# A change to a kernel

A Trainium2 kernel in raw Bass. Each change is traced through the code before it is run; then its result is given, and at the end why.

## The inputs

From the reference program:

~~~python
D_MODEL = 1024
BATCH = 1
SEQ = 256
DEPTH = 1
N_FOX_HEADS = 8
FOX_HEAD_DIM = 64
FOX_WIDTH = N_FOX_HEADS * FOX_HEAD_DIM
N_DIFF_HEADS = 4
DIFF_QK_DIM = 64
DIFF_V_DIM = 2 * DIFF_QK_DIM
DIFF_QK_WIDTH = N_DIFF_HEADS * 2 * DIFF_QK_DIM
DIFF_WIDTH = N_DIFF_HEADS * DIFF_V_DIM
MIX_WIDTH = FOX_WIDTH + DIFF_WIDTH
IN_SIZES = (FOX_WIDTH, FOX_WIDTH, FOX_WIDTH, N_FOX_HEADS,
            DIFF_QK_WIDTH, DIFF_QK_WIDTH, DIFF_WIDTH)
IN_WIDTH = sum(IN_SIZES)
IN_SPLITS = tuple(int(v) for v in np.cumsum(IN_SIZES)[:-1])
ROPE_THETA = 500000.0
ROPE_DIM = DIFF_QK_DIM // 4
D_FF = 2816
FFN_RESIDUAL_WEIGHT = 0.5
Q_BLOCK = 128
RMS_EPS = 1e-6
HG_HEADS = 8
HG_DK = 128
HG_DV = 128
HG_WIDTH = HG_HEADS * HG_DK
HG_CHUNK = 64
AT_HEADS = 8
AT_DH = 128
AT_WIDTH = AT_HEADS * AT_DH
MOBA_BLOCK = 256
MOBA_TOPK = 3
Q_CHUNK = 16
REL_BUCKETS = 32
REL_MAX_DIST = 128
D_FF_2 = -(-8 * D_MODEL // (3 * 256)) * 256
N_BRANCH = 2
NORM_EPS = 1e-6
IN_COLS = sum(IN_SIZES_2)
def setup_inputs(seed=0):
    out = dict(first_inputs(seed))
    for name, value in second_inputs(seed + 1).items():
        if name != "x":
            out[name + "_2"] = value
    return out
def setup_inputs(seed=0):
    import zlib
    import numpy as np
    out = dict(_drawn_inputs(seed))
    spreads = {}
    factors = {'ffn1_post_g': 3.858,
     'mix_post_g': 3.547,
     'fox_forget_b': 8.0,
     'diff_lambda_q1': 8.0,
     'diff_subln_g': 4.626,
     'ffn2_pre_g': 5.476,
     'ffn2_post_g': 7.928,
     'attn_norm_g_2': 5.625,
     'hg_out_norm_g_2': 8.0,
     'q_norm_g_2': 8.0,
     'k_norm_g_2': 8.0,
     'rel_bias_table_2': 5.003,
     'ffn_norm_g_2': 5.363}
    for name, (base, spread) in spreads.items():
        noise = np.random.default_rng([zlib.crc32(name.encode()), seed]).standard_normal(out[name].shape)
        drawn = base * np.exp(spread * noise) if base else spread * noise
        out[name] = __import__('jax').numpy.asarray(drawn.astype(out[name].dtype))
    for name, factor in factors.items():
        out[name] = (out[name] * factor).astype(out[name].dtype)
    return out
~~~

## The kernel

This version passes the check below. Parts that the changes do not touch are left out, as marked.

~~~python
from contextlib import ExitStack
import numpy as np
import concourse.bass as bass
from concourse import mybir
F32 = mybir.dt.float32
F32R = mybir.dt.float32r
BF16 = mybir.dt.bfloat16
U8 = mybir.dt.uint8
ALU = mybir.AluOpType
ACT = mybir.ActivationFunctionType
AX = mybir.AxisListType.X
P = 128
S = 256
TT = S // P
D = 1024
KT = D // P
D_FF = 2816
FC = 256
NC = D_FF // FC
BLK = 512
RING = 3
PIECE = 2048
EPS = 1e-6
LAM_INIT = 0.2
ROPE_THETA = 500000.0
# ... lines 26 to 35 left out
PROJ = 9 * 1024
# ... lines 37 to 50 left out
FILLS = [BY_HALF if u in (T_WOUT, T_WOUT2) else BY_TILE for u in range(9)]
C_ID, C_TRI, C_ONES, C_MASK, C_COS, C_SIN = 0, 128, 256, 384, 512, 528
# ... lines 53 to 58 left out
G_TURN, G_QG, G_KG, G_GAM, G_END = 0, 72, 73, 74, 90
def constants():
# ... lines 61 to 66 left out
    inv = np.float32(ROPE_THETA) ** (-np.arange(0, 16, 2, dtype=np.float32) / np.float32(16))
# ... lines 68 to 84 left out
def build(nc, x_d, wg_d, wu_d, wd_d, win_d, wout_d, win2_d, whg_d, wat_d, wout2_d,
          fixed_d, rows_d, post_d, rel_d, level_d, hot_d, out_d, row_d, skew_d):
    with ExitStack() as ctx:
        def sb(name, shape, dt=F32):
            return ctx.enter_context(nc.sbuf_tensor(name, shape, dt))
        def sem(name):
            return ctx.enter_context(nc.semaphore(name))
        x = sb("x", [P, TT, D])
        raw = sb("raw", [P, RING, PIECE])
        whi = sb("whi", [P, RING, PIECE], F32R)
        wlo = sb("wlo", [P, RING, PIECE], F32R)
        act_hi = sb("act_hi", [P, KT, S], F32R)
        act_lo = sb("act_lo", [P, KT, S], F32R)
        rows = sb("rows", [P, R_END])
        fixed = sb("fixed", [P, C_END + G_END])
        cst, cols = fixed[:, 0:C_END], fixed[:, C_END:C_END + G_END]
        level = sb("level", [P, len(LEVELS), P], U8)
        hot = sb("hot", [REL_BUCKETS, S])
        rel = sb("rel", [REL_BUCKETS, 8])
        id16 = sb("id16", [P, P], BF16)
        mask16 = sb("mask16", [P, P], BF16)
        xs = sb("xs", [P, TT, D])
        tmp = sb("tmp", [P, 2, BLK])
        junk = sb("junk", [P, D], BF16)
        post = sb("post", [P, D])
        with nc.sbuf_tensor("proj_rounded", [P, TT, PROJ], F32R) as proj_rounded:
            pass
        proj = sb("proj", [P, TT, PROJ])
        fgw = sb("fgw", [P, KT, 8])
        fgw_hi = sb("fgw_hi", [P, KT, 8], F32R)
        fgw_lo = sb("fgw_lo", [P, KT, 8], F32R)
        lf = sb("lf", [P, 5, TT, 8])
        lb = sb("lb", [P, 8, 8])
        lam = sb("lam", [P, 8])
        sums = sb("sums", [P, 60])
# ... lines 120 to 125 stand in the diff
        den = sb("den", [P, 4])
# ... lines 127 to 132 stand in the diff
        q_sb = sb("att_q", [P, 2, S])
        k_sb = sb("att_k", [P, 2, S])
        e_sb = sb("att_e", [P, 2, 3 * P])
        pT_sb = sb("att_pT", [P, 2, 3 * P])
        dec_sb = sb("att_dec", [P, 2, 3 * P])
        qd_sb = dec_sb[:, :, :].rearrange("p a n -> p (a n)")[:, 0:2 * S].rearrange("p (a n) -> p a n", a=2)
        acc = ctx.enter_context(nc.psum_tensor("acc", [P, TT, 2, BLK], F32))
        gu = ctx.enter_context(nc.psum_tensor("gu", [P, TT, BLK], F32))
        tp = ctx.enter_context(nc.psum_tensor("tp", [P, 2, BLK], F32))
        def block_banks(g):
            b = g - 6
            if b < 6:
                return [gu, acc[:, 0, :, :], acc[:, 1, :, :], tp, acc[:, 0, :, :], tp][g] if b < 0 else \
                    [gu, acc[:, 0, :, :], acc[:, 1, :, :]][b % 3]
            return [gu, tp][b % 2] if b < 14 else [acc[:, 0, :, :], tp][b % 2]
        FORMER = {4: 1, 5: 3, 9: 6, 10: 7, 11: 8, 12: 9, 14: 12, 15: 13, 16: 14, 17: 15, 18: 16, 19: 17, 21: 19, 22: 20, 23: 21}
        def heads(ap, n):
            return ap.rearrange("p (h n) -> p h n", h=n)
        idn = cst[:, C_ID:C_ID + P]
        tri = cst[:, C_TRI:C_TRI + P]
        ones = cst[:, C_ONES:C_ONES + P]
        x_in = [sem(f"x_in{t}") for t in range(TT)]
        head_in, bias_parts_in, tail_in = sem("head_in"), sem("bias_parts_in"), sem("tail_in")
        raw_in = [sem(f"raw_in{s}") for s in range(RING)]
        hi_ready, lo_ready, piece_used = sem("hi_ready"), sem("lo_ready"), sem("piece_used")
        row_product, row_copied, row_padded = sem("row_product"), sem("row_copied"), sem("row_padded")
        row_out, rows_spread, bias_in, post_in = sem("row_out"), sem("rows_spread"), sem("bias_in"), sem("post_in")
        dve_setup, act_setup = sem("dve_setup"), sem("act_setup")
        src_ready, turn_full, turn_scaled = sem("src_ready"), sem("turn_full"), sem("turn_scaled")
        act_hi_ready, act_lo_ready = sem("act_hi_ready"), sem("act_lo_ready")
# ... lines 163 to 168 stand in the diff
        gate_rows, gate_copied = sem("gate_rows"), sem("gate_copied")
        gate_product, gate_abs, gate_log = sem("gate_product"), sem("gate_abs"), sem("gate_log")
        log_f_ready, decay_sum, aug_ready, padded = (
            sem("log_f_ready"), sem("decay_sum"), sem("aug_ready"), sem("padded"))
        lb_in, lb_exp, lam_in, lam_exp = sem("lb_in"), sem("lb_exp"), sem("lam_in"), sem("lam_exp")
        roped, moba_normed = sem("roped"), sem("moba_normed")
        qkT_full, qT_ready, kT_ready = sem("qkT_full"), sem("qT_ready"), sem("kT_ready")
        scores_done, logits_ready = sem("scores_done"), sem("logits_ready")
        max_found, nmax_ready, exp_done = sem("max_found"), sem("nmax_ready"), sem("exp_done")
        rden_ready, lam_scaled, other_scaled = sem("rden_ready"), sem("lam_scaled"), sem("other_scaled")
        pT_full, pT_a, pT_d, pv_done, o_out = sem("pT_full"), sem("pT_a"), sem("pT_d"), sem("pv_done"), sem("o_out")
        hg_sig, hg_turned, hg_q_turned, hg_f, hg_q0 = (
            sem("hg_sig"), sem("hg_turned"), sem("hg_q_turned"), sem("hg_f"), sem("hg_q0"))
        hg_q, hg_k, hg_tot, hg_prod, hg_copied = (
            sem("hg_q"), sem("hg_k"), sem("hg_tot"), sem("hg_prod"), sem("hg_copied"))
        hg_cross, hg_o, hg_gate, hg_out = sem("hg_cross"), sem("hg_o"), sem("hg_gate"), sem("hg_out")
        merge_gates, merged = sem("merge_gates"), sem("merged")
        out_in = sem("out_in")
        block = ctx.enter_context(nc.Block())
        def landed(k, r):
            return 32 * (k // RING + 1) + 32 * r
        turned = acc[:, 1, :, :]
        def late(p):
            return (tp if p in (5, 7) else gu)[:, 0, :]
        def early(p):
            return (tp if p in (5, 7) else gu)[:, 1, 0:S]
        def o_bank(p):
            return acc[:, 0, p % 2, :] if 4 <= p < 8 else gu[:, 0, :]
# ... lines 197 to 210 left out
        def win_place(b, t):
            if b < 2:
                return heads(proj[:, t, b * 8 * AUG:(b + 1) * 8 * AUG], 8)[:, :, 0:64]
            return proj[:, t, FV + (b - 2) * BLK:FV + (b - 1) * BLK]
        def fill_bank(u, i):
            if u == T_WOUT and i < 2:
                return acc[:, 0, i, :]
            return {T_WHG: acc[:, 1, :, :], T_WAT: gu, T_WOUT2: gu}.get(u, tp)[:, i % 2, :]
        def turned_place(u, t, h):
            if u in (T_WHG, T_WOUT2):
                return [heads(proj_rounded[:, t, col + h * BLK:col + (h + 1) * BLK], 4) for col in (HF, HG)]
            return [a[:, 4 * h:4 * h + 4, t * P:(t + 1) * P] for a in (act_hi, act_lo)]
# ... lines 223 to 228 stand in the diff
        norms = []
        for name in ("pre0", "post0", "pre1", "diff", "post1", "pre2", "post2", "pre3", "moba_q", "moba_k", "hg",
                     "pre4"):
            if name == "diff":
                norms.append((name, 0, 2, 8, 1 / 128))
            elif name in ("moba_q", "moba_k"):
                norms += [(name, t, (26 if name == "moba_q" else 42) + 8 * t, 8, 1 / 128) for t in range(TT)]
            else:
                norms += [(name, t, 10 + 8 * t, 8, 1 / 128) if name == "hg" else
                          (name, t, t + (POST if name[:4] == "post" else 0), 1, 1 / D) for t in range(TT)]
        def norm_n(name, t=0):
            return [(m, a) for m, a, *_ in norms].index((name, t)) + 1
# ... lines 241 to 245 left out
        def tot_of(n, t):
# ... lines 247 to 250 left out
            at = 512 - (1024 >> (n - 1))
            return post[:, t * 512 + at:t * 512 + at + (1024 >> n)]
        @block.sync
        def _(sp):
            def load(k, r, parts):
                if k >= RING:
                    sp.wait_ge(lo_ready, k - RING + 1 + 3 * r)
                for dst, src in parts:
                    sp.dma_start(dst, src).then_inc(raw_in[k % RING], 16)
            def gate_up(f, k, r, c, j):
                dst = raw[:, k % RING, :].rearrange("p (k n) -> p k n", k=4)
                load(k, r, [(dst[:, :, w * FC:(w + 1) * FC],
                             m.rearrange("(k p) n -> p k n", p=P)[:, 4 * j:4 * j + 4, bass.ds(c * FC, FC)])
                            for w, m in enumerate((wg_d[f], wu_d[f]))])
            def down(f, k, r, c):
                dst = raw[:, k % RING, :].rearrange("p (k n) -> p k n", k=2)
                load(k, r, [(dst[:, w, :], wd_d[f][bass.ds(c * FC + w * P, P), :]) for w in range(2)])
# ... lines 268 to 280 left out
            def wide(w, k, r, col, j):
                dst = raw[:, k % RING, :].rearrange("p (k n) -> p k n", k=4)
                src = w.rearrange("(k p) n -> p k n", p=P)
                load(k, r, [(dst[:, 2 * a:2 * a + 2, :], src[:, 4 * j + 2 * a:4 * j + 2 * a + 2, bass.ds(col, BLK)])
                            for a in range(2)])
# ... lines 286 to 292 left out
            def post_gain(m):
                if m:
                    sp.wait_ge(x_ready, TT * m)
                else:
                    sp.wait_ge(dve_setup, 1)
                sp.dma_start(post[:, :], post_d[m:m + 1, :].to_broadcast([P, D])).then_inc(post_in, 16)
# ... lines 299 to 312 left out
            for t in range(TT):
                sp.wait_ge(x_ready, 4 * TT + t + 1)
# ... lines 315 to 317 left out
        def _(pe):
# ... lines 319 to 322 left out
            def half(k, r, banks, j, t, u=None, tiles=range(4)):
                if t == 0 and tiles[0] == 0:
                    pe.wait_ge(lo_ready, k + 1 + 3 * r)
                w_hi = whi[:, k % RING, :].rearrange("p (k n) -> p k n", k=4)
                w_lo = wlo[:, k % RING, :].rearrange("p (k n) -> p k n", k=4)
                for a in tiles:
                    f = 4 * j + a
                    hi, lo = (place[:, a, :] for place in turned_place(u, t, j))
                    mm = three(banks[:, t, :], hi, lo,
                               w_hi[:, a, :], w_lo[:, a, :], start=(f == 0), stop=(f == KT - 1))
                if t and tiles[-1] == 3:
                    mm.then_inc(piece_used, 1)
                return mm
            def wide(k, r, banks, j):
                half(k, r, banks, j, 0)
                half(k, r, banks, j, 1)
# ... lines 339 to 347 left out
            def fill(u, i, src):
# ... lines 349 to 352 left out
                for a in range(4):
                    mm = pe.transpose(fill_bank(u, i)[:, a * P:(a + 1) * P], src(t, 4 * h + a), idn)
# ... lines 355 to 360 left out
            def turn_x(u, t):
                if u == T_FFN1:
                    pe.wait_ge(x_in[t], 16)
                else:
                    pe.wait_ge(x_ready, TT * X_TURNS.index(u) - TT + t + 1)
                fills(u, lambda t, k: x[:, t, k * P:(k + 1) * P], 2 * t, 2 * t + 1)
            def start_block(u, n0, banks, meanwhile=lambda: None):
                turn_x(u, 0)
                meanwhile()
                filled(u, 1)
                half(n0, 0, banks, 0, 0)
                turn_x(u, 1)
                filled(u, 2)
                mm = half(n0 + 1, 0, banks, 1, 0)
                if u in (T_FFN1, T_FFN2, T_FFN3):
                    mm.then_inc(gu_first, 1)
                filled(u, 3)
                half(n0, 0, banks, 0, 1)
                filled(u, 4)
                half(n0 + 1, 0, banks, 1, 1)
            def from_proj(col):
# ... lines 382 to 421 stand in the diff
                step(n0 + 2, 0, 1, True)
# ... lines 423 to 445 stand in the diff
                for n in range(2):
                    for h in range(1 if kind == 1 else 2):
                        for t in range(TT):
                            if kind == 0:
                                src = proj[:, t, ((FQ, FK)[n] + (2 * i + h) * AUG):((FQ, FK)[n] + (2 * i + h + 1) * AUG)]
                            else:
                                col = (DQ, DK)[n] + i * P if kind == 1 else (AQ, AK)[n] + i * S + h * P
                                src = proj[:, t, col:col + P]
                            mm = pe.transpose(turned[0:src.shape[1], n, h * S + t * P:h * S + (t + 1) * P], src, idn)
                mm.then_inc(qkT_full, 1)
            def scores(p):
# ... lines 457 to 462 left out
                for h in range(2):
                    q = (qd_sb if kind == 1 else q_sb)[0:rows_used, h, :]
                    k = k_sb[0:rows_used, 0 if kind == 1 else h, :]
                    lt, el = late(p)[:, h * S:(h + 1) * S], early(p)[:, h * P:(h + 1) * P]
                    mm = pe.matmul(lt, q[:, P:S], k, start=True, stop=kind == 2)
                    if kind < 2:
                        mm = pe.matmul(lt[:, P:S], id16[:, :], mask16[:, :], start=False, stop=True)
# ... lines 470 to 575 left out
            def bias_rows():
                pe.wait_ge(bias_parts_in, 16 * 2)
                pe.matmul(acc[0:8, 0, 0, 0:S], rel[:, :], hot[:, :], start=True, stop=True).then_inc(row_product, 1)
# ... lines 579 to 582 left out
            for f in range(KT):
                hi, lo = act_hi[:, f, :], act_lo[:, f, :]
# ... lines 585 to 599 left out
            pe.matmul(tp[:, 1, 8:16], tri, f[1], start=False, stop=True).then_inc(decay_sum, 1)
# ... lines 601 to 623 left out
            for t in range(TT):
                for b in range(2):
                    mm = half(N_WOUT + 2 + b, 0, acc[:, :, b, :], 1, t)
                if t == 0:
                    mm.then_inc(acc_first, 1)
# ... lines 629 to 701 left out
            for t in range(TT):
                for b in range(2):
                    mm = half(N_WOUT2 + 2 + b, 0, acc[:, :, b, :], 1, t, T_WOUT2)
                if t == 0:
                    mm.then_inc(acc_first, 1)
# ... lines 707 to 709 left out
        def _(act):
            def hi(k, r=0):
                act.wait_ge(raw_in[k % RING], landed(k, r))
                if k >= RING:
                    act.wait_ge(piece_used, k - RING + 1 + 3 * r)
                act.activation(whi[:, k % RING, :], raw[:, k % RING, :], ACT.Copy).then_inc(hi_ready, 1)
            def fills(u, *which):
                if u in TURN_AFTER:
                    act.wait_ge(piece_used, TURN_AFTER[u])
# ... lines 719 to 723 left out
            def x_sums(m, t):
                if m:
                    act.wait_ge(x_ready, TT * (m - 1) + t + 1)
                else:
                    act.wait_ge(x_in[t], 16)
                if m or t:
                    act.wait_ge(row_sums, row_n(f"pre{m}", t) - 1)
                act.activation(junk[:, :], x[:, t, :], ACT.Square, accum_out=sums[:, t:t + 1]).then_inc(row_sums, 1)
            def acc_ready(j, t):
                if t == 0:
                    act.wait_ge(acc_first, j + 1)
                else:
                    act.wait_ge(piece_used, ACC_AFTER[j])
            def acc_sums(m, t):
                acc_ready(m, t)
                act.wait_ge(row_sums, row_n(f"post{m}", t) - 1)
                act.activation(junk[:, :], acc[:, t, :, :].rearrange("p b n -> p (b n)"), ACT.Square,
                               accum_out=sums[:, POST + t:POST + t + 1]).then_inc(row_sums, 1)
            def norms_between(m, u, n1):
                if m in (0, 1, 2):
                    acc_sums(m, 0)
                hi(n1 + 1)
                if m in (0, 1, 2):
                    acc_sums(m, 1)
                fills(u, 0, 1)
                x_sums(m + 1, 0)
                hi(n1 + 2)
                fills(u, 2, 3)
# ... lines 752 to 803 stand in the diff
                act.activation(dst, heads(src, 8) if len(dst.shape) == 3 else src, ACT.Copy, scale=rstd[:, 0:1])\
                   .then_inc(evac_a, 1)
            def block_out(n0, g0, h):
                j = h // 2
                if h % 2 and j % 2:
                    b = j // 2
                    evac(g0 + b, n0 + j + 1, win_place(b, 0) if g0 == 0 else proj[:, 0, b * BLK:(b + 1) * BLK])
            def next_hi(n0, g0, h):
                if h % 2:
                    hi(n0 + h // 2 + RING)
            def after(n0, g0, h):
                block_out(n0, g0, h)
                next_hi(n0, g0, h)
            def q_out(p):
                act.wait_ge(qkT_full, p + 1)
                if p // 4 == 1:
                    act.activation(qd_sb[0:64, 0, :], turned[0:64, 0, 0:S], ACT.Copy, scale=FOX_SCALE)
                    act.activation(qd_sb[64:P, 1, :], turned[64:P, 0, 0:S], ACT.Copy, scale=FOX_SCALE).then_inc(qT_ready, 1)
                else:
                    r = AUG if p < 4 else P
                    act.activation(q_sb[0:r, :, :], heads(turned[0:r, 0, :], 2), ACT.Copy,
                                   scale=FOX_SCALE if p < 4 else cols[:, G_QG:G_QG + 1]).then_inc(qT_ready, 1)
            def exps(p):
# ... lines 827 to 831 left out
                for h in range(2):
# ... lines 833 to 836 left out
                    last = act.activation(e_sb[:, h, S:3 * P], el, ACT.Exp, bias=nmx[:, n + 2 + h:n + 3 + h],
                                          accum_out=den[:, 2 + h:3 + h])
                last.then_inc(exp_done, 1)
            def weights_out(p):
# ... lines 841 to 843 left out
                act.activation(pT_sb[:, 0, :], turned[:, 0, 0:3 * P], ACT.Copy).then_inc(pT_a, 1)
# ... lines 845 to 889 left out
            act.activation(proj[0:8, 0, 0:S], acc[0:8, 0, 0, 0:S], ACT.Copy).then_inc(row_copied, 1)
# ... lines 891 to 894 left out
            act.activation(fgw_hi[:, :, :], fgw[:, :, :], ACT.Copy).then_inc(act_setup, 1)
            ffn(0, N_FFN1)
            act.wait_ge(row_out, 16)
            act.dma_start(skew_d.rearrange("(p h n) -> p h n", p=P, h=8),
                          row_d.rearrange("(o h) n -> o h n", o=1).to_broadcast([P, 8, TOEP])).then_inc(rows_spread, 16)
            hi(N_WIN)
            norms_between(0, T_WIN, N_WIN)
            act.wait_ge(rstd_ready, norm_n("pre1", 0))
# ... lines 903 to 931 left out
            act.wait_ge(rstd_ready, norm_n("pre3", 0))
# ... lines 933 to 940 left out
            for t in range(TT):
                act.activation(xs[:, t, :], proj[:, t, HF:HF + D], ACT.Sigmoid)
                act.activation(proj[:, t, HF:HF + D], proj[:, t, HF:HF + D], ACT.Sigmoid, scale=-1.0)
                act.activation(proj[:, t, HQ:HQ + D], proj[:, t, HQ:HQ + D], ACT.Copy, scale=HG_SCALE).then_inc(hg_sig, 1)
# ... lines 945 to 1010 left out
        def _(pool):
            steps = [0]
            def link(ins):
                steps[0] += 1
                ins.then_inc(pool_step, 1)
                pool.wait_ge(pool_step, steps[0])
            def norm(name, tile=None):
                for m, t, col, n, inv in norms:
                    if m != name or tile not in (None, t):
                        continue
                    if name[:2] in ("pr", "po"):
# ... lines 1022 to 1030 stand in the diff
                ins = pool.tensor_tensor(wlo[:, k % RING, s], raw[:, k % RING, s], whi[:, k % RING, s].bitcast(F32),
                                         ALU.subtract)
                if b:
                    ins.then_inc(lo_ready, 1)
                else:
                    link(ins)
            def norms_between(m, n1):
                if m < 3:
                    norm(f"post{m}", 0)
                pool.wait_ge(lo_ready, n1 + 1)
                rest_of(n1 + 1, 0)
                if m < 3:
                    norm(f"post{m}", 1)
                rest_of(n1 + 1, 1)
                norm(f"pre{m + 1}")
            link(pool.memset(mhalf[:, :], -0.5))
# ... lines 1047 to 1051 left out
            pool.dma_start(rows[:, :], rows_d.to_broadcast([P, R_END])).then_inc(tail_in, 16)
            pool.dma_start(post[:, 0:len(LEVELS) * P], level_d).then_inc(tail_in, 16)
            norm("pre0")
# ... lines 1055 to 1070 left out
            pool.wait_ge(lo_ready, N_WOUT + 2)
# ... lines 1072 to 1076 left out
            for n in range(2, len(LEVELS) + 2):
# ... lines 1078 to 1080 left out
                for t in range(TT if n <= len(LEVELS) else 1):
# ... lines 1082 to 1085 left out
                    pool.tensor_tensor(k, k, tot.to_broadcast([P, D // (2 * m), m]), ALU.mult).then_inc(hg_k, 1)
            norm("moba_k")
            for t in range(TT):
                v = heads(proj[:, t, AK:AK + D], 8)
                ins = pool.tensor_tensor(v, v, per(rstd[:, 42 + 8 * t:50 + 8 * t], P), ALU.mult)
# ... lines 1091 to 1100 left out
        def _(dve):
            steps = [0]
            def link(ins):
                steps[0] += 1
                ins.then_inc(dve_step, 1)
                dve.wait_ge(dve_step, steps[0])
            def lo(k, r=0):
                dve.wait_ge(hi_ready, k + 1 + 3 * r)
                dve.tensor_tensor(wlo[:, k % RING, :], raw[:, k % RING, :], whi[:, k % RING, :].bitcast(F32),
                                  ALU.subtract).then_inc(lo_ready, 1)
            def fills(u, *which):
                for first in which[::2]:
                    for i in (first, first + 1):
# ... lines 1114 to 1117 left out
                        at = G_TURN + 8 * u + 4 * FILLS[u][i][1]
                        dve.tensor_tensor(heads(tmp[:, f % 2, :], 4), heads(fill_bank(u, i), 4),
                                          per(cols[:, at:at + 4], P), ALU.mult).then_inc(turn_scaled, 1)
                    for i in (first, first + 1):
                        f = turn_n(u) + i
                        dve.wait_ge(act_hi_ready, f + 1)
                        hi, rest = turned_place(u, *FILLS[u][i])
                        dve.tensor_tensor(rest, heads(tmp[:, f % 2, :], 4), hi.bitcast(F32), ALU.subtract)\
                           .then_inc(act_lo_ready, 1)
            def postnorm(m, t):
                dve.wait_ge(rstd_ready, norm_n(f"post{m}", t))
                if t:
                    dve.wait_ge(piece_used, ACC_AFTER[m])
                else:
# ... lines 1132 to 1138 stand in the diff
            def residual(j, t):
                if t == 0:
# ... lines 1141 to 1148 stand in the diff
                fills(u, 0, 1)
                step(m, 1)
                fills(u, 2, 3)
                dve.wait_ge(lo_ready, n1 + 2)
# ... lines 1153 to 1189 stand in the diff
                dve.tensor_scalar(dst, heads(src, 8) if len(dst.shape) == 3 else src, rstd[:, 1:2], None, ALU.mult)\
                   .then_inc(evac_d, 1)
            def block_out(n0, g0, h):
                j = h // 2
                if h % 2 and j % 2:
                    b = j // 2
                    evac(g0 + b, n0 + j + 1, win_place(b, 1) if g0 == 0 else proj[:, 1, b * BLK:(b + 1) * BLK])
            def next_lo(n0, g0, h):
                j = h // 2
                if h % 2:
                    lo(n0 + j + RING)
            def after(n0, g0, h):
                block_out(n0, g0, h)
                next_lo(n0, g0, h)
            def k_out(p):
                dve.wait_ge(qkT_full, p + 1)
                if p // 4 == 1:
                    dve.tensor_copy(k_sb[:, 0, :], turned[:, 1, 0:S]).then_inc(kT_ready, 1)
                elif p < 4:
                    dve.tensor_copy(k_sb[0:AUG, :, :], heads(turned[0:AUG, 1, :], 2)).then_inc(kT_ready, 1)
                else:
                    dve.tensor_scalar(k_sb[:, :, :], heads(turned[:, 1, :], 2), cols[:, G_KG:G_KG + 1], None, ALU.mult)\
                       .then_inc(kT_ready, 1)
            def maxima(p):
                dve.wait_ge(scores_done, p + 1)
                lt, el = heads(late(p), 2), heads(early(p), 2)
                if p >= 8:
# ... lines 1217 to 1223 left out
                    dve.scalar_tensor_tensor(out=dst[:, :, S:3 * P], in0=el, scalar=MOBA_SCALE, in1=b[1],
                                             op0=ALU.mult, op1=ALU.add).then_inc(logits_ready, 1)
# ... lines 1226 to 1246 left out
            def output(p):
# ... lines 1248 to 1258 left out
                for t in range(TT):
                    for h in range(1 if kind == 1 else 2):
                        r = rden[:, n + (0 if t else 2) + h:n + (0 if t else 2) + h + 1]
                        col = (MIX + i * P + 64 * h, MIX + BLK + i * P, AQ + i * S + h * P)[kind]
                        if kind == 1:
                            ins = dve.scalar_tensor_tensor(out=proj[:, t, col:col + P], in0=o[0][t], scalar=r,
# ... lines 1265 to 1308 left out
            dve.memset(proj[0:8, 0, S:TOEP], MASKED).then_inc(row_padded, 1)
# ... lines 1310 to 1320 left out
            dve.tensor_tensor(fgw_lo[:, :, :], fgw[:, :, :], fgw_hi[:, :, :].bitcast(F32), ALU.subtract).then_inc(dve_setup, 1)
# ... lines 1322 to 1326 left out
            dve.wait_ge(rstd_ready, norm_n("pre1", 1))
# ... lines 1328 to 1331 left out
            dve.tensor_copy(tmp[0:8, 1, 0:S], tp[0:8, 0, 0:S]).then_inc(gate_copied, 1)
            g0, g1 = cols[:, G_GAM:G_GAM + 8], cols[:, G_GAM + 8:G_GAM + 16]
            link(dve.tensor_tensor(lb[:, 0, :], g0, g1, ALU.max))
            dve.tensor_tensor(lb[:, 1, :], g0, lb[:, 0, :], ALU.subtract)
            dve.tensor_tensor(lb[:, 2, :], g1, lb[:, 0, :], ALU.subtract).then_inc(lb_in, 1)
# ... lines 1337 to 1342 left out
            for t in range(TT):
                ins = dve.scalar_tensor_tensor(out=lf[:, 0, t, :], in0=tp[:, 0, 8 * t:8 * t + 8], scalar=rstd[:, t:t + 1],
# ... lines 1345 to 1357 left out
            dve.scalar_tensor_tensor(out=lf[:, 4, :, :], in0=lf[:, 0, :, :], scalar=0.0, in1=lf[:, 3, :, :],
                                     op0=ALU.min, op1=ALU.subtract).then_inc(log_f_ready, 1)
# ... lines 1360 to 1377 left out
            dve.wait_ge(rstd_ready, norm_n("diff"))
            for t in range(TT):
                d = heads(proj[:, t, MIX + BLK:MIX + 2 * BLK], 4)
                dve.tensor_tensor(d, d, per(rstd[:, 2 + 4 * t:6 + 4 * t], P), ALU.mult).then_inc(src_ready, 1)
            fills(T_WOUT, 2, 3)
            dve.wait_ge(lo_ready, N_WOUT + 3)
# ... lines 1384 to 1389 left out
            dve.wait_ge(rstd_ready, norm_n("pre3", 1))
# ... lines 1391 to 1399 left out
            for t in range(TT):
# ... lines 1401 to 1405 left out
                dve.tensor_tensor(f, f, per(lb[:, 6, :], P), ALU.add).then_inc(hg_f, 1)
# ... lines 1407 to 1432 left out
            def diag(n, t):
# ... lines 1434 to 1436 left out
                if n == 0:
                    ins = dve.tensor_tensor(dst, src, idn.rearrange("p (o n) -> p o n", o=1).to_broadcast([P, 8, P]), ALU.mult)
# ... lines 1439 to 1441 left out
            def square_sums(name, t):
                dve.wait_ge(head_squares, head_n(name, t))
                at = {"moba_q": 26, "moba_k": 42, "hg": 10}[name] + 8 * t
                dve.tensor_reduce(sums[:, at:at + 8], heads(xs[:, t, :], 8), AX, ALU.add).then_inc(head_sums, 1)
# ... lines 1446 to 1457 left out
            for t in range(TT):
                dve.wait_ge(rstd_ready, norm_n("moba_q", t))
                v = heads(proj[:, t, AQ:AQ + D], 8)
                ins = dve.tensor_tensor(v, v, per(rstd[:, 26 + 8 * t:34 + 8 * t], P), ALU.mult)
# ... lines 1462 to 1465 left out
            for t in range(TT):
                dve.wait_ge(rstd_ready, norm_n("hg", t))
                dve.tensor_tensor(heads(proj[:, t, HQ:HQ + D], 8), heads(acc[:, t, :, :].rearrange("p b n -> p (b n)"), 8),
                                  per(rstd[:, 10 + 8 * t:18 + 8 * t], P), ALU.mult).then_inc(hg_out, 1)
# ... lines 1470 to 1488 left out
            def merge_hg(b):
                dve.wait_ge(piece_used, N_WHG + 2 + 2 * b)
                dve.wait_ge(merge_gates, TT)
                for t in range(TT):
                    total, gate = (proj[:, t, col + b * BLK:col + (b + 1) * BLK] for col in (HI, G0))
                    dve.tensor_tensor(total, acc[:, t, b, :], gate, ALU.mult).then_inc(merged, 1)
            def merge_at(b):
                dve.wait_ge(piece_used, N_WAT + 2 + 2 * b)
# ... lines 1497 to 1500 left out
                dve.tensor_tensor(total, total, gate, ALU.add).then_inc(src_ready, 1)
# ... lines 1502 to 1531 left out
        return np.repeat(of(name, P, 1), times, axis=1)
# ... lines 1533 to 1570 left out
~~~

## The check

Each version is built for the chip and then run in the instruction-level simulator with its race detector on. The run must end, and the outputs must be finite and agree with the reference within bounds. A version can fail by a data race, a semaphore race, a deadlock, NaN or inf, wrong values, a read of memory that it has not written, or a refusal by the build. The simulator fills memory that was never written with NaN and refuses most reads of bytes that still belong to an earlier tile. The race detector takes semaphore waits and drains, with what follows from them, as order. Queue order serves between TensorE's matmuls and transposes, except in the row-tile case below; on another engine it does not order a compute instruction's write after an earlier compute instruction's read, whatever the distance. It also counts as data races, when nothing orders them, two engines on one PSUM bank and 32-partition quadrant, reads included; two matmuls from different row tiles of one tiling mode into one bank and quadrant; and two Pool instructions in which different Q7 cores both read or both write the same 16 partitions, the cores being counted from each operand's start partition. A wait on an engine's compute instruction covers its earlier compute instructions. Most reads of SBUF or PSUM bytes last written under another tensor's name are refused, padding included.

## Change 1, to the kernel above

~~~diff
--- before.py
+++ after.py
@@ -120,6 +120,7 @@
         ms = sb("ms", [P, 32])
         rstd = sb("rstd", [P, 60])
         mhalf = sb("mhalf", [P, 32])
+        rp2 = sb("rp2", [P, TT])
         warm = sb("warm", [P, 3])
         mx = sb("mx", [P, 8])
         nmx = sb("nmx", [P, 8])
@@ -127,6 +128,7 @@
         rden = sb("rden", [P, 12])
         with ExitStack() as ffn_part:
             sil, hid = (ffn_part.enter_context(nc.sbuf_tensor(n, [P, TT, FC], F32)) for n in ("sil", "hid"))
+            rowr = ffn_part.enter_context(nc.sbuf_tensor("rowr", [P, S], F32))
             hT_hi, hT_lo = (ffn_part.enter_context(nc.sbuf_tensor(n, [P, 2, S], F32R)) for n in ("hT_hi", "hT_lo"))
         with nc.sbuf_tensor("hg_attn", [P, 8, 3, P], F32) as attnT:
             pass
@@ -163,6 +165,8 @@
         row_sums, head_squares, head_sums = sem("row_sums"), sem("head_squares"), sem("head_sums")
         rstd_ready, pool_step, dve_step = sem("rstd_ready"), sem("pool_step"), sem("dve_step")
         sil_ready, h_ready, hT_full = sem("sil_ready"), sem("h_ready"), sem("hT_full")
+        gate_full, gate_scaled = sem("gate_full"), sem("gate_scaled")
+        rstd_turned, rowr_ready = sem("rstd_turned"), sem("rowr_ready")
         hT_hi_ready, hT_lo_ready = sem("hT_hi_ready"), sem("hT_lo_ready")
         acc_first, gu_first, x_ready = sem("acc_first"), sem("gu_first"), sem("x_ready")
         evac_a, evac_d = sem("evac_a"), sem("evac_d")
@@ -223,6 +227,8 @@
         X_TURNS = [T_FFN1, T_WIN, T_FFN2, T_WIN2, T_FFN3]
         def last_hT(h, t):
             return h[:, 2 * t:2 * t + 2, P:2 * P]
+        def last_tile(h, a):
+            return h[:, a:a + 3:2, P:2 * P]
         def turn_n(u):
             return 4 * u
         POST = 58
@@ -382,40 +388,60 @@
                 return lambda t, k: proj[:, t, col + k * P:col + (k + 1) * P]
             def ffn(f, n0):
                 h0, h1 = 2 * f * NC, f * (NC + 1)
-                def hidden_to(bank, c, tiles):
+                g0 = 2 * f * (NC - 1)
+                def turn_hidden():
+                    pe.wait_ge(h_ready, h0 + 2)
                     for a in range(2):
-                        for t in tiles:
-                            mm = pe.transpose(tp[:, bank, a * S + t * P:a * S + (t + 1) * P],
+                        for t in range(TT):
+                            mm = pe.transpose(tp[:, 0, a * S + t * P:a * S + (t + 1) * P],
                                               hid[:, t, a * P:(a + 1) * P], idn)
                     mm.then_inc(hT_full, 1)
-                def turn_hidden(c):
-                    pe.wait_ge(h_ready, h0 + 2 + 2 * c)
-                    hidden_to(0, c, range(TT))
-                def down(k, r, hT, first, last, t):
-                    if t == 0:
+                def turn_rstd():
+                    pe.wait_ge(rstd_ready, norm_n(f"pre{2 * f}", 1))
+                    for t in range(TT):
+                        mm = pe.transpose(tp[:, 1, t * P:(t + 1) * P], rstd[:, t:t + 1].to_broadcast([P, P]), idn)
+                    mm.then_inc(rstd_turned, 1)
+                def gate_up(k, r, c, j):
+                    pe.wait_ge(lo_ready, k + 1 + 3 * r)
+                    w_hi = whi[:, k % RING, :].rearrange("p (k n) -> p k n", k=4)
+                    w_lo = wlo[:, k % RING, :].rearrange("p (k n) -> p k n", k=4)
+                    for a in range(2):
+                        if j == 0:
+                            pe.wait_ge(h_ready, h0 + 2 * c - 1 + a)
+                        for m in range(2):
+                            out, at = gu[:, a, m * S:(m + 1) * S], slice(m * FC + a * P, m * FC + (a + 1) * P)
+                            for n in range(4):
+                                x_hi, x_lo = act_hi[:, 4 * j + n, :], act_lo[:, 4 * j + n, :]
+                                first, last = j == 0 and m == 0 and n == 0, j == 1 and n == 3
+                                pe.matmul(out, w_hi[:, n, at], x_hi, start=first, stop=False, skip_group_check=True)
+                                pe.matmul(out, w_hi[:, n, at], x_lo, start=False, stop=False, skip_group_check=True)
+                                mm = pe.matmul(out, w_lo[:, n, at], x_hi, start=False, stop=last, skip_group_check=True)
+                        if j == 1 and a == 0:
+                            mm.then_inc(gate_full, 1)
+                    mm.then_inc(piece_used, 1)
+                def down(k, r, hT, first, last, t, tiles=range(2)):
+                    if t == 0 and tiles[0] == 0:
                         pe.wait_ge(lo_ready, k + 1 + 3 * r)
                     w_hi = whi[:, k % RING, :].rearrange("p (k n) -> p k n", k=2)
                     w_lo = wlo[:, k % RING, :].rearrange("p (k n) -> p k n", k=2)
-                    for a in range(2):
+                    for a in tiles:
                         for b in range(2):
                             mm = three(acc[:, t, b, :], *hT(a, t), w_hi[:, a, b * BLK:(b + 1) * BLK],
                                        w_lo[:, a, b * BLK:(b + 1) * BLK], start=first and a == 0,
                                        stop=last and a == 1)
-                    if t:
+                    if t and tiles[-1] == 1:
                         mm.then_inc(piece_used, 1)
                     return mm
                 def of_step(a, t):
                     return tuple(h[:, a, t * P:(t + 1) * P] for h in (hT_hi, hT_lo))
                 def of_last(a, t):
                     return tuple(last_hT(h, t)[:, a, :] for h in (act_hi, act_lo))
-                def gu_free(c, t):
-                    pe.wait_ge(h_ready, h0 + 2 * c - 1 + t)
                 def step(k, r, c, first):
-                    for t in range(TT):
-                        gu_free(c, t)
-                        half(k, r, gu, 0, t)
-                    turn_hidden(c - 1)
-                    wide(k + 1, r, gu, 1)
+                    gate_up(k, r, c, 0)
+                    if first:
+                        turn_rstd()
+                        turn_hidden()
+                    gate_up(k + 1, r, c, 1)
                     pe.wait_ge(hT_lo_ready, h1 + c)
                     for t in range(TT):
                         down(k + 2, r, of_step, first, False, t)
@@ -423,23 +449,15 @@
                 with pe.Fori(2, NC - 1) as c:
                     step(n0 - 1 + 6, c - 2, c, False)
                 k = n0 + 3 * NC - 4
-                gu_free(NC - 1, 0)
-                half(k, 0, gu, 0, 0)
-                turn_hidden(NC - 2)
-                half(k + 1, 0, gu, 1, 0).then_inc(gu_first, 1)
-                gu_free(NC - 1, 1)
-                half(k, 0, gu, 0, 1)
-                half(k + 1, 0, gu, 1, 1)
+                gate_up(k, 0, NC - 1, 0)
+                gate_up(k + 1, 0, NC - 1, 1)
                 pe.wait_ge(hT_lo_ready, h1 + NC - 1)
-                pe.wait_ge(h_ready, h0 + 2 * NC - 1)
-                hidden_to(0, NC - 1, [0])
                 down(k + 2, 0, of_step, False, False, 0)
-                pe.wait_ge(h_ready, h0 + 2 * NC)
-                hidden_to(1, NC - 1, [1])
-                pe.wait_ge(hT_lo_ready, h1 + NC)
-                down(k + 3, 0, of_last, False, True, 0).then_inc(acc_first, 1)
+                for a in range(2):
+                    pe.wait_ge(hT_lo_ready, h1 + NC + a)
+                    mm = down(k + 3, 0, of_last, False, True, 0, [a])
+                mm.then_inc(acc_first, 1)
                 down(k + 2, 0, of_step, False, False, 1)
-                pe.wait_ge(hT_lo_ready, h1 + NC + 1)
                 down(k + 3, 0, of_last, False, True, 1)
             def turn_qk(p):
                 kind, i = divmod(p, 4)
@@ -752,52 +770,54 @@
                 x_sums(m + 1, 1)
             def ffn(f, n0):
                 h0, h1 = 2 * f * NC, f * (NC + 1)
-                def silu(c, t):
-                    if f or not isinstance(c, int) or c:
-                        act.wait_ge(h_ready, h0 + 2 * c - 1 + t)
+                g0 = 2 * f * (NC - 1)
+                def silu_first(t):
+                    if t == 0:
+                        act.wait_ge(gu_first, f + 1)
+                    else:
+                        act.wait_ge(piece_used, n0 + 2)
+                    if f:
+                        act.wait_ge(h_ready, h0 - 1 + t)
                     act.activation(sil[:, t, :], gu[:, t, 0:FC], ACT.Silu, scale=rstd[:, t:t + 1]).then_inc(sil_ready, 1)
-                def edge_silu(k, c, t):
-                    if t == 0:
-                        act.wait_ge(gu_first, 2 * f + (2 if c else 1))
-                    else:
-                        act.wait_ge(piece_used, k + 1)
-                    silu(c, t)
-                def both(k, r, c):
-                    act.wait_ge(piece_used, k + 1 + 3 * r)
-                    for t in range(TT):
-                        silu(c, t)
-                def hidden(k, r, c):
-                    act.wait_ge(hT_full, h1 + 1 + c)
-                    if k:
-                        act.wait_ge(piece_used, k + 1 + 3 * r)
+                def silu(c, a):
+                    act.wait_ge(gate_scaled, g0 + 2 * c - 1 + a)
+                    act.activation(sil[:, a, :], sil[:, a, :], ACT.Silu).then_inc(sil_ready, 1)
+                def hidden_first():
+                    act.wait_ge(hT_full, f + 1)
                     act.activation(hT_hi[:, :, :], tp[:, 0, :].rearrange("p (a n) -> p a n", a=2), ACT.Copy)\
                        .then_inc(hT_hi_ready, 1)
+                    act.wait_ge(rstd_turned, f + 1)
+                    act.activation(rowr[:, :], tp[:, 1, 0:S], ACT.Copy).then_inc(rowr_ready, 1)
+                def hidden(k, r, c):
+                    act.wait_ge(h_ready, h0 + 2 * c + 2)
+                    act.wait_ge(piece_used, k + 1 + 3 * r)
+                    act.activation(hT_hi[:, :, :], hid[:, :, :], ACT.Copy).then_inc(hT_hi_ready, 1)
                 act.wait_ge(rstd_ready, norm_n(f"pre{2 * f}", 0))
-                edge_silu(n0 + 1, 0, 0)
+                silu_first(0)
                 hi(n0 + 3)
                 act.wait_ge(rstd_ready, norm_n(f"pre{2 * f}", 1))
-                edge_silu(n0 + 1, 0, 1)
+                silu_first(1)
                 hi(n0 + 4)
-                hidden(0, 0, 0)
+                hidden_first()
                 hi(n0 + 5)
-                both(n0 + 3, 0, 1)
+                for a in range(2):
+                    silu(1, a)
                 hi(n0 + 6)
                 hi(n0 + 7)
                 with act.Fori(2, NC - 1) as c:
                     hidden(n0 + 4, c - 2, c - 1)
                     hi(n0 + 8, c - 2)
-                    both(n0 + 6, c - 2, c)
+                    for a in range(2):
+                        silu(c, a)
                     hi(n0 + 9, c - 2)
                     hi(n0 + 10, c - 2)
                 last = n0 + 3 * NC - 1
                 hidden(last - 4, 0, NC - 2)
-                edge_silu(last - 2, NC - 1, 0)
                 hi(last)
-                edge_silu(last - 2, NC - 1, 1)
-                for t in range(TT):
-                    act.wait_ge(hT_full, h1 + NC + t)
-                    act.activation(last_hT(act_hi, t), heads(tp[:, t, :], 2)[:, :, t * P:(t + 1) * P], ACT.Copy)\
-                       .then_inc(hT_hi_ready, 1)
+                for a in range(2):
+                    silu(NC - 1, a)
+                    act.wait_ge(h_ready, h0 + 2 * NC - 1 + a)
+                    act.activation(last_tile(act_hi, a), heads(hid[:, a, :], 2), ACT.Copy).then_inc(hT_hi_ready, 1)
             def evac(g, used, dst):
                 act.wait_ge(piece_used, used)
                 src = block_banks(g)[:, 0, :]
@@ -1022,9 +1042,14 @@
                         pool.wait_ge(row_sums, row_n(name, t))
                     else:
                         pool.wait_ge(head_sums, head_n(name, t))
+                    if name in ("post0", "post2"):
+                        inv = rp2[:, t:t + 1]
                     link(pool.tensor_scalar(ms[:, 0:n], sums[:, col:col + n], inv, EPS, ALU.mult, ALU.add))
                     pool.tensor_tensor(rstd[:, col:col + n], ms[:, 0:n], mhalf[:, 0:n], ALU.pow).then_inc(rstd_ready, 1)
                     pool.wait_ge(rstd_ready, norm_n(name, t))
+                if name in ("pre0", "pre2") and tile in (None, 1):
+                    link(pool.tensor_tensor(rp2[:, :], rstd[:, 0:TT], rstd[:, 0:TT], ALU.mult))
+                    link(pool.tensor_scalar(rp2[:, :], rp2[:, :], 1 / D, None, ALU.mult))
             def rest_of(k, b):
                 pool.wait_ge(hi_ready, k + 1)
                 s = slice(b * PIECE // 2, (b + 1) * PIECE // 2)
@@ -1132,7 +1157,7 @@
                     dve.wait_ge(post_in, 16 * (m + 1))
                 r = rstd[:, POST + t:POST + t + 1]
                 if m != 1:
-                    link(dve.tensor_scalar(r, r, 0.5, None, ALU.mult))
+                    link(dve.tensor_scalar(r, r, rstd[:, t:t + 1], 0.5, ALU.mult, ALU.mult))
                 link(dve.scalar_tensor_tensor(out=xs[:, t, :], in0=acc[:, t, :, :].rearrange("p b n -> p (b n)"), scalar=r,
                                               in1=post[:, :], op0=ALU.mult, op1=ALU.mult))
                 dve.tensor_tensor(x[:, t, :], x[:, t, :], xs[:, t, :], ALU.add).then_inc(x_ready, 1)
@@ -1141,8 +1166,12 @@
                     dve.wait_ge(acc_first, j + 1)
                 else:
                     dve.wait_ge(piece_used, ACC_AFTER[j])
-                dve.tensor_tensor(x[:, t, :], x[:, t, :], acc[:, t, :, :].rearrange("p b n -> p (b n)"), ALU.add)\
-                   .then_inc(x_ready, 1)
+                y = acc[:, t, :, :].rearrange("p b n -> p (b n)")
+                if j == 4:
+                    dve.scalar_tensor_tensor(out=x[:, t, :], in0=y, scalar=rstd[:, t:t + 1], in1=x[:, t, :],
+                                             op0=ALU.mult, op1=ALU.add).then_inc(x_ready, 1)
+                else:
+                    dve.tensor_tensor(x[:, t, :], x[:, t, :], y, ALU.add).then_inc(x_ready, 1)
             def norms_between(m, u, n1):
                 step = residual if m == 3 else postnorm
                 step(m, 0)
@@ -1153,37 +1182,55 @@
                 lo(n1 + 2)
             def ffn(f, n0):
                 h0, h1 = 2 * f * NC, f * (NC + 1)
-                def product(c, t):
-                    dve.wait_ge(sil_ready, h0 + 2 * c + t + 1)
-                    if f or not isinstance(c, int) or c:
-                        dve.wait_ge(hT_full, h1 + c)
-                    dve.scalar_tensor_tensor(out=hid[:, t, :], in0=gu[:, t, FC:2 * FC], scalar=rstd[:, t:t + 1],
-                                             in1=sil[:, t, :], op0=ALU.mult, op1=ALU.mult).then_inc(h_ready, 1)
-                def both(c):
-                    for t in range(TT):
-                        product(c, t)
+                g0 = 2 * f * (NC - 1)
+                def product_first(t):
+                    dve.wait_ge(sil_ready, h0 + t + 1)
+                    dve.tensor_tensor(hid[:, t, :], gu[:, t, FC:2 * FC], sil[:, t, :], ALU.mult).then_inc(h_ready, 1)
+                def scale_gate(k, r, c, a):
+                    if a == 0:
+                        dve.wait_ge(gate_full, f * (NC - 1) + c)
+                    else:
+                        dve.wait_ge(piece_used, k + 1 + 3 * r)
+                    dve.tensor_tensor(sil[:, a, :], gu[:, a, 0:S], rowr[:, :], ALU.mult).then_inc(gate_scaled, 1)
+                def product(c, a):
+                    dve.wait_ge(sil_ready, h0 + 2 * c + a + 1)
+                    dve.tensor_tensor(hid[:, a, :], gu[:, a, S:2 * S], sil[:, a, :], ALU.mult).then_inc(h_ready, 1)
+                def hidden_first():
+                    dve.wait_ge(hT_hi_ready, h1 + 1)
+                    dve.tensor_tensor(hT_lo[:, :, :], tp[:, 0, :].rearrange("p (a n) -> p a n", a=2),
+                                      hT_hi[:, :, :].bitcast(F32), ALU.subtract).then_inc(hT_lo_ready, 1)
                 def hidden(c):
                     dve.wait_ge(hT_hi_ready, h1 + 1 + c)
-                    dve.tensor_tensor(hT_lo[:, :, :], tp[:, 0, :].rearrange("p (a n) -> p a n", a=2),
-                                      hT_hi[:, :, :].bitcast(F32), ALU.subtract).then_inc(hT_lo_ready, 1)
-                product(0, 0)
+                    dve.tensor_tensor(hT_lo[:, :, :], hid[:, :, :], hT_hi[:, :, :].bitcast(F32), ALU.subtract)\
+                       .then_inc(hT_lo_ready, 1)
+                product_first(0)
                 lo(n0 + 3)
-                product(0, 1)
+                product_first(1)
                 lo(n0 + 4)
-                with dve.Fori(1, NC - 1) as c:
+                hidden_first()
+                lo(n0 + 5)
+                dve.wait_ge(rowr_ready, f + 1)
+                for a in range(2):
+                    scale_gate(n0 + 3, 0, 1, a)
+                    product(1, a)
+                lo(n0 + 6)
+                lo(n0 + 7)
+                with dve.Fori(2, NC - 1) as c:
                     hidden(c - 1)
-                    lo(n0 + 5, c - 1)
-                    both(c)
-                    lo(n0 + 6, c - 1)
-                    lo(n0 + 7, c - 1)
+                    lo(n0 + 8, c - 2)
+                    for a in range(2):
+                        scale_gate(n0 + 6, c - 2, c, a)
+                        product(c, a)
+                    lo(n0 + 9, c - 2)
+                    lo(n0 + 10, c - 2)
                 hidden(NC - 2)
-                product(NC - 1, 0)
                 lo(n0 + 3 * NC - 1)
-                product(NC - 1, 1)
-                for t in range(TT):
-                    dve.wait_ge(hT_hi_ready, h1 + NC + t)
-                    dve.tensor_tensor(last_hT(act_lo, t), heads(tp[:, t, :], 2)[:, :, t * P:(t + 1) * P],
-                                      last_hT(act_hi, t).bitcast(F32), ALU.subtract).then_inc(hT_lo_ready, 1)
+                for a in range(2):
+                    scale_gate(n0 + 3 * NC - 3, 0, NC - 1, a)
+                    product(NC - 1, a)
+                    dve.wait_ge(hT_hi_ready, h1 + NC + a)
+                    dve.tensor_tensor(last_tile(act_lo, a), heads(hid[:, a, :], 2), last_tile(act_hi, a).bitcast(F32),
+                                      ALU.subtract).then_inc(hT_lo_ready, 1)
             def evac(g, used, dst):
                 dve.wait_ge(piece_used, used)
                 src = block_banks(g)[:, 1, :]
~~~

### Trace

**1. Inventory in diff order.**
- Allocations: `rp2` [P,2], resident; `rowr` [P,256] F32 in the FFN scope, between `hid` and `hT_hi`.
- Semaphores: `gate_full`, `gate_scaled`, `rstd_turned`, `rowr_ready`. Helper: `last_tile`.
- PE: chunks 1..10 use weights as the stationary operand, giving feature-major gate and up in `gu`. Only chunk 0 is transposed, `rstd` is turned into `tp` bank 1, and the tail is split by `a`.
- ACT: `silu_first`, in-place `silu`, `hidden_first` with the `rowr` copy, `hidden` from `hid`.
- Pool: `rp2` as the post-norm factor.
- DVE: post scale and last residual take `rstd[:, t]`; `product_first`, `scale_gate`, `product`, `hidden`.

**2. Space and names.** The FFN scope grows from 8 to 9 KiB. It closes before the attention buffers, which take 2+2+3+3+3 = 13 KiB over the same bytes, so the peak grows only by `rp2`'s 8 bytes plus padding. The whole total cannot be formed, as `R_END` is in left-out lines. `rowr` is written by ACT in each FFN before DVE's `wait_ge(rowr_ready, f + 1)`. `rp2` is written at pre0/pre2 before post0/post2.

**3. Scaling algebra.** Chunk 0: `silu(gate*rstd) * up`. Later chunks: `silu(gate*rowr) * up`. Both leave `up` unscaled, so `acc` lacks one factor r per token.
- post0/post2 use r²/D as `inv`, so the variance is that of r·acc. The output scale is rstd_post·r·0.5.
- FFN3 uses `rstd[:, t]` in `j == 4`. Norm names pre0, pre2, pre4 match f = 0, 1, 2.
- `rowr`: the transpose of `rstd[:, t:t+1]` broadcast gives out[j,i] = rstd[i], tokens t*128+i, the order of `act_hi`'s S axis.

The values agree.

**4. Could `rstd[:, 0:2]` be overwritten before postnorm reads it?** pre1 tile t needs ACT's `x_sums`, which waits for `x_ready` of that tile, posted after postnorm's scale. Closed. `rp2`'s arithmetic runs after the wait on both tiles' `rstd_ready`, and each step is linked. The post0 read is linked before pre2 rewrites it.

**5. Matmul groups in `gu`.** Bank a holds gate in 0:256 and up in 256:512. Only j=0, m=0, n=0 has `start`. The Trainium skill's PSUM page says that this clears bits over the whole 2 KiB bank and written quadrants, so m=1's first matmul overwrites and its later ones add. Both column groups then run on through j=1 with no second start. Weight columns `m*FC + a*P` match the load's `w*FC`. Operands are F32R from SBUF, output 256 fp32 columns. The bank is not cleared twice.

**6. Bank reuse.** For c=1, PE waits `h_ready` h0+1, then h0+2: `product_first(0)`, `(1)`. For c=5: h0+9, h0+10, which are `product(4,0)`, `(4,1)`. For c=10: h0+19, h0+20. DVE reads bank 0 after `gate_full` while PE works in bank 1, and bank 1 after `piece_used`: n0+4 for c=1, n0+7 for c=2, n0+31 for c=10, each the second gate piece. ACT no longer reads `gu` after chunk 0. Each bank has one engine at a time.

**7. Counts.** `gate_full` gets 10 per FFN, matching `f*(NC-1)+c`. `gate_scaled` gets 20, matching g0. `sil_ready` and `h_ready` get 22, matching h0. `hT_hi_ready`: 1 first, 8 in the loop, 1 for NC-2, 2 last = 12 = NC+1, and `hT_lo_ready` the same. `hT_full`, `rstd_turned`, `rowr_ready`, `gu_first` get one each, waited at f+1. `piece_used` still rises once per piece: `tiles[-1] == 1` holds for the default range.

**8. Deadlock, first trips.** ACT: silu 0, hi n0+3, silu 1, hi n0+4, `hidden_first`. DVE meanwhile does both products and both `lo`s without needing `hT_full`. PE gate_up(n0+2) needs `lo_ready` n0+3 and h0+2, both available, then turns both tiles. ACT hi(n0+5) needs `piece_used` n0+3, met. `scale_gate(1,0)` needs piece n0+3's lo, done before `hidden_first`. ACT hi(n0+7) needs n0+5, the down step, whose `hT_lo_ready` h1+1 and `lo_ready` n0+5 are posted.
Trip c=2: ACT hidden waits h0+4 and n0+5; DVE hidden waits h1+2; `lo(n0+8)` waits ACT's hi, which needs gate_up(n0+5), runnable at h0+3, h0+4. Hi(n0+10) needs down(n0+7), whose input is ready. At c=9 the last piece is n0+31; hi(n0+32) needs `piece_used` n0+30, given by gate_up(n0+29). No cycle.

**9. Same-engine write after read on DVE.** Does `product(c,a)` overwrite `hid` while `hidden(c-1)` still reads it? `product` waits on ACT's `silu(c,a)`, which waited on `gate_scaled` of a DVE instruction after `hidden(c-1)`. Ordered. `scale_gate(c,a)` overwrites `sil`, read by `product(c-1,a)`: `gate_full` comes from PE after it waited for both products' `h_ready`. Ordered. For c=1 PE read `hid` in the transposes; `hT_full` → ACT → `hT_hi_ready` → DVE orders it.

**10. `hT_hi`, `hT_lo`.** ACT's `hidden` waits for `piece_used` of the previous down (n0+5 for c=1; last-3 at the end, covering piece last-4). DVE's earlier read of `hT_hi` precedes the product ACT waits on. DVE's `hT_lo` write follows through `hT_hi_ready`.

**11. Tail.** `last_tile(h,a)` writes k-tiles a and a+2, tokens 128:256; `last_hT(h,t)[:, a, :]` reads 2t+a: the same places. PE reads tiles 0..3 only for j=0. ACT writes after product(10,a), which follows `gate_full` from j=1, so j=0 is complete; j=1 reads tiles 4..7. ACT's write for a=1 waits on product(10,1), which follows DVE's subtraction for a=0. PE waits h1+11 and h1+12 before each half of tile 0. Tile 1 comes afterwards.

**12. `tp` and next blocks.** PE writes `tp` only after `filled(u, 4)`; the body of `filled` is left out. ACT on bank 1 and DVE on bank 0 use different banks. `rowr_ready` reaches PE through DVE's products, so later fills follow both reads. The next block's `gu` writes follow h1+12, hence the last product. For f≥1, `product_first` follows ACT's former `hid` reads through `sil_ready`, and DVE's own through PE, `gu_first` and ACT.

**13. Legality.** DVE operations have one PSUM input. `tensor_scalar` mixes a [P,1] pointer and an immediate on Pool and DVE. The Trainium skill does not say whether Pool takes the pointer form. The zero-step transpose operand and `skip_group_check` depend on behaviour not shown, and nothing printed speaks against them.

**14. Forecast.** No printed line gives a fault. The riskiest new access is ACT's and DVE's write into `act_hi`/`act_lo` tiles 0..3 while gate-up matmuls are still running; `gate_full`, posted inside j=1, closes it. A pass is expected, with remaining doubt on operand forms at the build.

Verdict before the run: it passes the check (chance of passing: 85 in 100).

### Result

The version passed the check. It also gave the right result on a Trainium2 chip.

## Why change 1 passed

A near version deadlocked:

~~~text
DeadlockException: Deadlock detected!
simulate(): machine quiescent with 48 timeline(s) still parked — deadlock:
  core 0 I-1854: parked on SemWait { wait: SyncWait { sync_type: semaphore, id: 132, ant_name: Some("h_ready"), wait_mode: sem_ge_imm, wait_value: Some(24), wait_reg: None }, receive_overhead_ns: 29 }
  core 0 I-1871: parked on DeviceA
~~~

From that version to this one:

~~~diff
--- before.py
+++ after.py
@@ -1186,6 +1186,4 @@
                 def product_first(t):
                     dve.wait_ge(sil_ready, h0 + t + 1)
-                    if f:
-                        dve.wait_ge(hT_lo_ready, h1 + t)
                     dve.tensor_tensor(hid[:, t, :], gu[:, t, FC:2 * FC], sil[:, t, :], ALU.mult).then_inc(h_ready, 1)
                 def scale_gate(k, r, c, a):
~~~

The delicate place is `product_first(t)` for `f` of 1 or more. It overwrites `hid[:, t, :]`, which the former FFN's tail subtraction on the same engine read. The check does not let queue order protect such a write.

The order comes from a chain. The tail subtraction posts `hT_lo_ready`. PE waits for `h1 + NC + a` with both values of `a` before its last down products, and only later posts the next `gu_first`. `silu_first` waits for that, and `product_first` keeps `dve.wait_ge(sil_ready, h0 + t + 1)`. ACT's own earlier reads of `hid` precede the same `sil_ready`.

The near version added `dve.wait_ge(hT_lo_ready, h1 + t)`. Each FFN posts 1 + 8 + 1 + 2 = 12, so at `f = 1`, where `h1` is 12, `t = 0` passes. `t = 1` needs 13, which only `hidden_first()` posts, later on the same DVE queue. Product 24 is therefore never posted. The message shows a wait for `h_ready` 24, which is `h0 + 2` with `h0 = 22`. That is likely PE in `gate_up` at `c = 1`, `a = 1`; the message does not name the engine, and its second entry is cut off.

The deciding rule comes from the code: an in-order queue cannot wait for an increment that stands behind the wait. Without that line the existing chain gives the order and nothing blocks.

The trace in hindsight. The forecast was right. Step 12 decided it: for later FFNs it orders DVE's own former reads of `hid` "through PE, `gu_first` and ACT", which makes a direct `hT_lo_ready` wait unnecessary. Steps 7 and 8 supply the counts, 12 `hT_lo_ready` increments per FFN, and a first trip without a cycle. Step 12 noted that the body of `filled` is left out, so the reuse of `tp` rested partly on unseen lines. The result settles step 13's doubts about the pointer scalar on Pool, the zero-step transpose operand and `skip_group_check`: the build took them, and the chip run gave the right result.

To carry over. When a buffer's consumers move to another engine and its waits are rewritten, check for each wait in a repeated block that, with the base count of the second call, its increment does not stand later on the waiting queue. Check too whether an existing chain through other engines already orders the reuse.
